# A change to a kernel

A Trainium2 kernel in Tile. Each change is traced through the code before it is run; then its result is given, and at the end why.

## The inputs

From the reference program:

~~~python
D_MODEL = 1024
BATCH = 1
SEQ = 1024
DEPTH = 1
CTX_LEN = 256
GRID_W = 64
CHUNK = 128
ROWS_PER_CHUNK = CHUNK // GRID_W
MIX_W = D_MODEL
S5_W = D_MODEL // 4
GM_W = MIX_W - S5_W
GM_HEAD_DIM = 128
GM_HEADS = GM_W // GM_HEAD_DIM
S5_GROUP = 16
S5_GROUPS = S5_W // S5_GROUP
S5_STATE = 64
IN_COLS = S5_W + 2 * GM_W
N_EXPERTS = 16
CAPACITY_FACTOR = 2
D_FF = 2816
ALPHA = (2.0 * DEPTH) ** 0.25
BETA = (8.0 * DEPTH) ** -0.25
LN_EPS = 1e-6
kernel_name = 'hybrid_gmlp_s5_ecmoe_prefix_dit_block'
_first_inputs = setup_inputs
_narrow_inputs = setup_inputs
~~~

The reference program's inputs, by name, type and shape:

~~~text
x: float32 [1, 1024, 1024]
c: float32 [1, 1024]
ctx: float32 [1, 256, 1024]
c_ctx: float32 [1024]
w_ada: float32 [1, 1024, 6144]
b_ada: float32 [1, 6144]
w_in: float32 [1, 1024, 1792]
gm_ws: float32 [1, 6, 128, 128]
gm_bs: float32 [1, 6, 128]
s5_a_re: float32 [1, 2, 16, 64]
s5_a_im: float32 [1, 2, 16, 64]
s5_log_step: float32 [1, 2, 16]
s5_b_re: float32 [1, 2, 16, 64, 16]
s5_b_im: float32 [1, 2, 16, 64, 16]
s5_c_re: float32 [1, 2, 16, 16, 64]
s5_c_im: float32 [1, 2, 16, 16, 64]
s5_d: float32 [1, 16, 16]
s5_w_glu: float32 [1, 256, 256]
s5_b_glu: float32 [1, 256]
w_out: float32 [1, 1024, 1024]
ln1_g: float32 [1, 1024]
ln1_b: float32 [1, 1024]
w_router: float32 [1, 1024, 16]
moe_w_gate: float32 [1, 16, 1024, 2816]
moe_w_up: float32 [1, 16, 1024, 2816]
moe_w_down: float32 [1, 16, 2816, 1024]
ln2_g: float32 [1, 1024]
ln2_b: float32 [1, 1024]
~~~

## The kernel

This version passes the check below. Parts that the changes do not touch are left out, as marked.

~~~python
import math
from contextlib import ExitStack
import concourse.bass as bass
import concourse.tile as tile
from concourse import mybir
from concourse._compat import with_exitstack
F32 = mybir.dt.float32
F32R = mybir.dt.float32r
BF = mybir.dt.bfloat16
I32 = mybir.dt.int32
AF = mybir.ActivationFunctionType
OP = mybir.AluOpType
PSUM = bass.MemoryType.PSUM
D = 1024
SEQ = 1024
NT = SEQ // 128
E = 16
DFF = 2816
ALPHA = 2.0 ** 0.25
LN_EPS = 1e-6
MAGIC = 12582912.0
PI = math.pi
PPE = 33
PULL0 = 12
PULL1 = 2
PULL2 = 4
AHEAD = 4
SMALL = [("ident", 128), ("combo", 130), ("before", 128), ("cc", 16), ("b_ada", 48), ("gm_bs", 6), ("b_glu", 2),
         ("w_router", 128), ("dcol", 8), ("id2", 16), ("tidx", 8), ("pidx", 1), ("slots", 128)]
def bc(ap, shape):
    return ap.to_broadcast(shape)
class S5:
    def __init__(self, nc, pool, psum, psum_tr, ident, id2, dcol):
        self.nc, self.ps, self.ptr = nc, psum, psum_tr
        self.ident, self.id2, self.dcol = ident, id2, dcol
        self.half = [pool, pool]
    def more(self, pool):
        self.half[1] = pool
    def t(self, name, *shape, tag=None, q=0):
        return self.half[q % 2].tile([128, *shape], F32, name=name, tag=tag or name)
# ... lines 41 to 54 left out
    def cmul(self, o, a, b, t):
        v = self.nc.vector
        v.tensor_tensor(t[0], a[0], b[0], OP.mult)
        v.tensor_tensor(t[1], a[1], b[1], OP.mult)
        v.tensor_tensor(t[2], a[0], b[1], OP.mult)
        v.tensor_tensor(t[3], a[1], b[0], OP.mult)
        v.tensor_tensor(o[0], t[0], t[1], OP.subtract)
        v.tensor_tensor(o[1], t[2], t[3], OP.add)
    def powers(self, out, base, n, t, sq):
# ... lines 64 to 68 left out
        k, i, cur = 2, 0, base
        while k < n:
            nxt = (sq[0][:, :, i:i + 1], sq[1][:, :, i:i + 1])
            self.cmul(nxt, cur, cur, [x[:, :, 0:1] for x in t])
            m = min(k, n - k)
            self.cmul([o[:, :, k:k + m] for o in out], [o[:, :, 0:m] for o in out],
                      [bc(x, [128, 16, m]) for x in nxt], [x[:, :, 0:m] for x in t])
            cur, k, i = nxt, k + m, i + 1
            yield
        return cur
    def flip(self, out, src, n, order):
        for c in range(2):
            o = out[c].rearrange("p (q d r) k -> p q d r k", q=4, d=2)
            s = src[c].rearrange("p (q d r) k -> p q d r k", q=4, d=2)
            for d in range(2):
                x = s[:, :, d, :, 0:n]
                self.nc.vector.tensor_copy(o[:, :, d], x if order[d] > 0 else x[:, :, :, ::-1])
    def load(self, src):
        self.par = self.t("par", 4, 160, tag="z0").rearrange("p a b -> p (a b)")
        self.nc.sync.dma_start(self.par[:, 0:560], src[:, 0:560])
    def load_c(self, src):
        self.pc = self.t("pc", 512)
        self.nc.sync.dma_start(self.pc, src[:, 560:1072])
    def params(self):
# ... lines 93 to 141 left out
        v.tensor_tensor(y, lm, ai, OP.mult)
        v.tensor_tensor(x, x, y, OP.subtract)
        v.tensor_tensor(fi, x, inv, OP.mult)
        yield
        self.bb = (self.t("bbr", 16, 16), self.t("bbi", 16, 16))
        self.bz = (self.t("bzr", 16, 32), self.t("bzi", 16, 32))
        self.cmul(self.bb, (bc(fr[:, :, None], [128, 16, 16]), bc(fi[:, :, None], [128, 16, 16])), (br, bi), t4)
        for i in range(2):
            v.memset(self.bz[i], 0.0)
            for gp in range(2):
                rows = slice(64 * gp, 64 * gp + 64)
                v.tensor_scalar(self.bz[i][rows, :, 16 * gp:16 * gp + 16], self.bb[i][rows], -1.0 if i else 1.0, None,
                                op0=OP.mult)
        yield
# ... lines 156 to 158 left out
        v.tensor_tensor(self.r8, x, x, OP.mult)
        yield from self.powers(pw, [x[:, :, None] for x in lam], 9, t4, sq)
        self.pa = [self.t(f"pa{i}", 16, 9) for i in range(2)]
        self.pb = [self.t(f"pb{i}", 16, 8) for i in range(2)]
# ... lines 163 to 178 left out
        yield
        w8 = yield from self.powers(pw, ph, 16, t4, sq)
        self.eb = [self.t(f"eb{i}", 16, 16) for i in range(2)]
        self.flip(self.eb, pw, 16, (1, -1))
# ... lines 183 to 186 left out
        for c in range(2):
            v.tensor_copy(b16[c], w16[c])
        yield from self.powers(pw, b16, 10, t4, sq)
        self.ea = [self.t(f"ea{i}", 16, 10) for i in range(2)]
        self.flip(self.ea, pw, 10, (1, -1))
    def tmps(self, *shape):
        n = 1
        for s in shape:
            n *= s
        r = []
        for i in range(2):
            x = self.t(f"tmp{i}", 640, tag=f"tmp{i}")[:, 0:n]
            if len(shape) == 3:
                x = x.rearrange("p (a b c) -> p a b c", a=shape[0], b=shape[1])
            elif len(shape) == 2:
                x = x.rearrange("p (a b) -> p a b", a=shape[0])
            r.append(x)
        return r
    def cmul2(self, o, a, b, t, conj=False):
        v = self.nc.vector
        v.tensor_tensor(t[0], a[0], b[0], OP.mult)
        v.tensor_tensor(t[1], a[1], b[1], OP.mult)
        yield
        v.tensor_tensor(o[0], t[0], t[1], OP.add if conj else OP.subtract)
        v.tensor_tensor(t[0], a[0], b[1], OP.mult)
        yield
        v.tensor_tensor(t[1], a[1], b[0], OP.mult)
        v.tensor_tensor(o[1], t[0], t[1], OP.subtract if conj else OP.add)
        yield
    def lift_b(self, q):
        c = slice(4 * q, 4 * q + 4)
        sh = [128, 4, 8, 16]
        self.bl = [self.t(f"bl{i}", 4, 8, 16, tag=f"bp{i}", q=q) for i in range(2)]
        yield from self.cmul2(self.bl, [bc(x[:, c, :, None], sh) for x in self.pb],
                              [bc(x[:, c, None, :], sh) for x in self.bb], self.tmps(4, 8, 16))
    def turn_b(self):
        self.blT = [self.t(f"blT{i}", 4, 128) for i in range(2)]
        for i in range(2):
            ps = self.ptr()
            for k in range(4):
                self.nc.tensor.transpose(ps[:, k * 128:(k + 1) * 128], self.bl[i][:, k].rearrange("p j h -> p (j h)"),
                                         self.ident)
            self.nc.scalar.activation(self.blT[i].rearrange("p c x -> p (c x)"), ps, AF.Copy)
    def lift_c(self, q):
        c = slice(4 * q, 4 * q + 4)
        sh = [128, 4, 9, 16]
        cri = [self.pc[:, 256 * i:256 * i + 256].rearrange("p (c h) -> p c h", h=16) for i in range(2)]
        self.cx = [self.t(f"cx{i}", 4, 9, 16, q=q) for i in range(2)]
        yield from self.cmul2(self.cx, [bc(x[:, c, :, None], sh) for x in self.pa],
                              [bc(x[:, c, None, :], sh) for x in cri], self.tmps(4, 9, 16))
    def phasors(self, q):
        c = slice(4 * q, 4 * q + 4)
        sh = [128, 4, 10, 16]
        e = [self.t(f"e{i}", 4, 160) for i in range(2)]
        yield from self.cmul2([x.rearrange("p c (a b) -> p c a b", a=10) for x in e],
                   [bc(x[:, c, :, None], sh) for x in self.ea], [bc(x[:, c, None, :], sh) for x in self.eb],
                   self.tmps(4, 10, 16))
        self.e = e
    def toeplitz(self, q, dma, tz):
        nc, v = self.nc, self.nc.vector
        t0 = self.t("t0", 2, 16, 16)[0:32]
        ps = self.ptr()
        for d in range(2):
            for r in range(2):
                cc = d * 2 + r
                for i in range(2):
                    nc.tensor.matmul(ps[0:32, cc * 128:(cc + 1) * 128], self.bz[i][:, 4 * q + cc, :],
                                     self.cx[i][:, cc, d:d + 8, :].rearrange("p b h -> p (b h)"),
                                     start=(i == 0), stop=(i == 1))
        x = ps.rearrange("p (d r b h) -> p d r b h", d=2, r=2, b=8)[0:32]
        nc.scalar.activation(t0[:, :, 7:15, :], x[:, 0], AF.Copy)
        nc.scalar.activation(t0[:, :, 0:7, :], x[:, 1, :, 0:7], AF.Copy)
        nc.scalar.activation(t0[:, :, 15, :], x[:, 1, :, 7], AF.Copy)
        yield "pause"
        v.tensor_tensor(t0[:, :, 7], t0[:, :, 7], t0[:, :, 15], OP.add)
        for r in range(2):
            v.scalar_tensor_tensor(t0[:, r, 7, :], self.id2[0:32], self.dcol[0:32, 2 * q + r:2 * q + r + 1],
                                   t0[:, r, 7, :], op0=OP.mult, op1=OP.add)
        yield "pause"
        dma(tz[q], t0.rearrange("p r b h -> p (r b h)"))
        yield "pause"
        yield "pause"
        self.T = self.t("T", 2, 2, 128, q=q)
        for gp in range(2):
            o = tz[q, 16 * gp:16 * gp + 16]
            dma(self.T[:, :, gp], bass.AP(tensor=o.tensor, offset=o.offset, ap=[[16, 8], [512, 16], [256, 2], [1, 128]]))
    def drive(self, q, u, mm):
        nc, v = self.nc, self.nc.vector
        self.z = [self.t(f"z{i}", 4, 160) for i in range(2)]
        ps = []
        for d in range(2):
            for i in range(2):
                p = (self.ptr if d else mm)()
                ps.append(p[:, 0:320].rearrange("p (r n) -> p r n", r=2))
                for r in range(2):
                    for gp in range(2):
                        rows = slice(gp * 64, gp * 64 + 64)
                        g = 4 * q + 2 * r + gp
                        w = self.blT[i][:, d * 2 + r, rows]
                        if d == 0:
                            nc.tensor.matmul(p[rows, r * 160:r * 160 + 160], w, u[:, g, :], start=True, stop=True)
                        else:
                            nc.tensor.matmul(p[rows, r * 160:r * 160 + 128], w, u[:, g, 32:160], start=True,
                                             stop=True)
                            nc.tensor.matmul(p[rows, r * 160 + 128:r * 160 + 160], w, u[:, g, 0:32], start=True,
                                             stop=True)
            yield "pause"
        for d in range(2):
            c = slice(2 * d, 2 * d + 2)
            yield from self.cmul2([x[:, c] for x in self.z], [x[:, c] for x in self.e], ps[2 * d:2 * d + 2],
                                  self.tmps(2, 160), conj=True)
    def scan(self, q):
        v = self.nc.vector
        for i in range(2):
            for c in range(4):
                z = self.z[i][:, c]
                if c >= 2:
                    z = z[:, ::-1]
                if c % 2 == 0:
                    yield
                v.tensor_tensor_scan(z, bc(self.r8[:, 4 * q + c:4 * q + c + 1], [128, 160]), z, 0.0, OP.mult, OP.add)
        self.P = [self.t(f"P{i}", 4, 128, tag=f"bp{i}", q=q) for i in range(2)]
        for d in range(2):
            c = slice(2 * d, 2 * d + 2)
            n = slice(31, 159) if d == 0 else slice(1, 129)
            er, ei = (x[:, c, n] for x in self.e)
            zr, zi = (x[:, c, n] for x in self.z)
            t = self.tmps(2, 128)
            yield
            v.tensor_tensor(t[0], er, zr, OP.mult)
            v.tensor_tensor(t[1], ei, zi, OP.mult)
            v.tensor_tensor(self.P[0][:, c], t[0], t[1], OP.subtract)
            yield
            v.tensor_tensor(t[0], er, zi, OP.mult)
            v.tensor_tensor(t[1], ei, zr, OP.mult)
            v.scalar_tensor_tensor(self.P[1][:, c], t[0], -1.0, t[1], op0=OP.mult, op1=OP.subtract)
    def read(self, q, u, mm, P, T, cx):
        nc = self.nc
        out = [mm(), mm()]
        for r in range(2):
            o = [ps[:, r * 128:(r + 1) * 128] for ps in out]
            for gp in range(2):
                g = 2 * r + gp
                nc.tensor.matmul(o[gp], u[:, 4 * q + g, 32:160], T[:, r, gp, :], start=True, stop=False)
            for d in range(2):
                cc = d * 2 + r
                for i in range(2):
                    for gp in range(2):
                        rows = slice(gp * 64, gp * 64 + 64)
                        nc.tensor.matmul(o[gp], P[i][rows, cc, :],
                                         cx[i][rows, cc, 1 - d:9 - d, :].rearrange("p b h -> p (b h)"),
                                         start=False, stop=(d == 1 and i == 1))
        return [ps[:, 0:256].rearrange("p (r i h) -> p r i h", r=2, i=8) for ps in out]
@with_exitstack
def block_kernel(ctx: ExitStack, tc: tile.TileContext, a: dict, out: bass.AP):
    nc = tc.nc
    v, act, pe, pool = nc.vector, nc.scalar, nc.tensor, nc.gpsimd
    dram = ctx.enter_context(tc.tile_pool(name="dram", bufs=1, space=bass.MemoryType.DRAM))
    K = ctx.enter_context(tc.tile_pool(name="consts", bufs=1))
    S_ = ctx.enter_context(tc.tile_pool(name="slots", bufs=1))
    ctx.enter_context(tc.manual_schedule())
    pp = tc.tile_pool(name="psum", bufs=1, space=PSUM)
    banks = {"pool": pp.__enter__(), "mm": 4, "tr": 2, "ac": 2}
    def bank(name):
        return banks["pool"].tile([128, 512], F32, name=name, bufs=banks[name])
    def mm():
        return bank("mm")
    def trp():
        return bank("tr")
    def acp():
        return bank("ac")
    x_d = a["x"].rearrange("(t p) d -> t p d", p=128)
    mix_d = dram.tile([NT, 128, 768], F32, name="mix_d")
    n2_d = dram.tile([SEQ, D], F32, name="n2_d")
    tz_d = dram.tile([4, 32, 512], F32, name="tz_d")
    g_d = dram.tile([2, D], F32, name="g_d")
    acc_d = dram.tile([SEQ, D], F32, name="acc_d")
# ... lines 364 to 366 left out
    for h in range(1, 6):
        for _ in range(2 if h < 4 else 1):
            ada_at[pair] = len(src)
            src += [a["w_ada"][8 + 2 * pair], a["w_ada"][9 + 2 * pair]]
            pair += 1
        if h < 5:
            w_at[h + 1] = len(src)
            src.append(a["w_in"][h + 2])
    wo_at = len(src)
    src += [a["w_out"][i] for i in (1, 2, 3, 0)]
    n_pre = len(src)
    seq = []
    for e in range(E):
        for n in range(6):
            g = 2 if n < 5 else 1
            b = e * PPE + n * 6
            seq += [(e, n, "g", j, b + j) for j in range(g)]
# ... lines 384 to 388 left out
    raw = {}
    state = {"next": 0}
    def load_next():
        i = state["next"]
        if i >= len(src):
            return
        if i < 8:
            t = S_.tile([128, 2048], F32, name="rawa", tag="big", bufs=8)
        else:
            tag = "raw" if i < n_pre else ("raw", "wh", "wl")[(i - n_pre) % 3]
            t = S_.tile([128, 2048], F32, name="raw", tag=tag, bufs=2)
        nc.sync.dma_start(t, src[i])
        raw[i] = t
        state["next"] = i + 1
    sp = K.tile([128, a["small"].shape[1]], F32, name="sp")
    nc.sync.dma_start(sp, a["small"])
    off = {}
    o = 0
    for name, w in SMALL:
        off[name] = sp[:, o:o + w]
        o += w
    ident, combo, before = off["ident"], off["combo"], off["before"]
    bcol = off["b_ada"].rearrange("p (c o) -> p c o", o=1)
    w_r = off["w_router"].rearrange("p (k e) -> p k e", e=E)
    mhalf = K.tile([128, 8], F32, name="mhalf")
    v.memset(mhalf, -0.5)
    def stats(x, st, mv, rstd, w=512):
        for i in range(x.shape[1] // w):
            v.bn_stats(st[:, i], x[:, i * w:(i + 1) * w])
        v.bn_aggr(mv, st)
        pool.tensor_scalar(rstd, mv[:, 1:2], LN_EPS, None, op0=OP.add)
        pool.tensor_tensor(rstd, rstd, mhalf[:, 0:1], OP.pow)
    def open_pool(name, side=None):
        c = tc.tile_pool(name=name, bufs=1, side=side) if side else tc.tile_pool(name=name, bufs=1)
        return c, c.__enter__()
    def close(c):
        c.__exit__(None, None, None)
    def row_stats(x):
        st = K.tile([128, 2, 6], F32, name="st", bufs=3)
        mv = K.tile([128, 2], F32, name="mv", bufs=3)
        rstd = K.tile([128, 1], F32, name="rstd", bufs=3)
        stats(x, st, mv, rstd)
        return mv, rstd
    pa, A_ = open_pool("s5", "right")
    px, X_ = open_pool("tokens", "right")
    pw, W_ = open_pool("workA")
    s5 = S5(nc, A_, acp, trp, ident, off["id2"], off["dcol"])
    s5.load(a["s5par"])
    items = [("c", t) for t in range(2)] + [("x", t) for t in range(NT)]
    NI = len(items)
    tok, turned, xm = {}, {}, {}
    def tok_load(i):
        if i >= NI:
            return
        kind, t = items[i]
        xt = X_.tile([128, D], F32, name="xt", bufs=3)
        nc.sync.dma_start(xt, x_d[t] if kind == "x" else a["ctx"][t * 128:(t + 1) * 128])
        tok[i] = [xt, None]
    def tok_stats(i):
        if i < NI:
            tok[i][1] = row_stats(tok[i][0])
    def tok_norm(i):
        if i < NI:
            xt, (mv, rstd) = tok[i]
            v.tensor_scalar(xt, xt, mv[:, 0:1], rstd, op0=OP.subtract, op1=OP.mult)
    def tok_turn(i):
        if i >= NI:
            return
        xt = tok.pop(i)[0]
        turned[i] = []
        for half in range(2):
            p = trp()
            for c in range(4):
                k = 4 * half + c
                pe.transpose(p[:, c * 128:(c + 1) * 128], xt[:, k * 128:(k + 1) * 128], ident)
            turned[i].append(p)
    def take(i):
        kind, t = items[i]
        s = slice(t % 2 * 128, t % 2 * 128 + 128)
        return [x[:, :, s] for x in xm[kind, t // 2]]
    def tok_mod(i):
# ... lines 470 to 472 left out
        if t % 2 == 0:
            xm[kind, t // 2] = [S_.tile([128, 8, 256], F32R, name=n, tag="big", bufs=8) for n in ("xmH", "xmL")]
        mod = mod1[:, :, 0 if kind == "x" else 1]
        hi, lo = take(i)
        for half, p in enumerate(turned.pop(i)):
            t = X_.tile([128, 4, 128], F32, name="xmt", bufs=2)
            for c in range(4):
                k = 4 * half + c
                act.activation(t[:, c], p[:, c * 128:(c + 1) * 128], AF.Identity, scale=mod[:, 8 + k:9 + k],
                               bias=mod[:, k:k + 1])
            s = slice(4 * half, 4 * half + 4)
            act.activation(hi[:, s], t, AF.Copy)
            v.tensor_tensor(lo[:, s], t, hi[:, s].bitcast(F32), OP.subtract)
    def ada_piece(i, p):
        t = raw[i].rearrange("p (k n) -> p k n", k=8)
        for r in range(2):
            for c in range(4):
                k = 2 * c + r
                pe.matmul(p[32 * c:32 * c + 32], s_t[:, k, :], t[:, k, :], start=(r == 0), stop=(r == 1),
                          tile_position=(0, 32 * c))
    def ada_pair(i, pl, tag, bufs):
        p = mm()
        ada_piece(i, p[:, 0:256])
        ada_piece(i + 1, p[:, 256:512])
        rows = pl.tile([128, 512], F32, name="arow", tag=tag, bufs=bufs)
        act.activation(rows, p, AF.Copy)
        return rows
    def conv_w(i):
        h = S_.tile([128, 8, 256], F32R, name="wh", bufs=2)
        l = S_.tile([128, 8, 256], F32R, name="wl", bufs=2)
        t = raw[i].rearrange("p (k n) -> p k n", k=8)
        act.activation(h, t, AF.Copy)
        v.tensor_tensor(l, t, h.bitcast(F32), OP.subtract)
        return h, l
    def proj(p, xh, xl, w):
        for k in range(8):
            pe.matmul(p, xh[:, k], w[0][:, k], start=(k == 0), stop=False)
            pe.matmul(p, xh[:, k], w[1][:, k], start=False, stop=False)
            pe.matmul(p, xl[:, k], w[0][:, k], start=False, stop=(k == 7))
    zk = A_.tile([128, 8, 256], F32, name="zk")
    def z_s5(i):
        kind, t = items[i]
        if kind == "c":
            t += 6
        p = mm()
        proj(p[:, 0:256], *take(i), ws5)
        z = X_.tile([128, 256], F32, name="zs5", bufs=2)
        act.activation(z, p[:, 0:256], AF.Copy)
        pool.dma_start(zk[t * 16:(t + 1) * 16], z)
    def by_group(q, t, s):
        act.activation(t[s], zk.rearrange("p j (g h) -> p g j h", h=16)[s, 4 * q:4 * q + 4, ::-1], AF.Copy)
        return t.rearrange("p g j h -> p g (j h)")
    ctx_done, lat_done = [], []
    def s5_flow():
        yield from s5.params()
        while not ctx_done:
            yield "pause"
        U = A_.tile([128, 16, 160], F32, name="U")
        c = slice(96, 128)
        for q2 in range(2):
            zts = [by_group(2 * q2 + q, A_.tile([128, 4, 8, 16], F32, name="zt", tag=f"bp{q}"), c) for q in range(2)]
            yield "pause"
            p = trp()
            for g in range(8):
                pe.transpose(p[:, g * 32:(g + 1) * 32], zts[g // 4][c, g % 4], ident[c, c])
            act.activation(U[:, 8 * q2:8 * q2 + 8, 0:32], p[:, 0:256].rearrange("p (g c) -> p g c", g=8), AF.Copy)
        yield from s5.lift_b(0)
        yield from s5.lift_c(0)
        yield "pause"
        s5.turn_b()
        yield from s5.phasors(0)
        yield "pause"
        yield from s5.toeplitz(0, act.dma_start, tz_d)
        while not lat_done:
            yield "pause"
        for g4 in range(4):
            zt = by_group(g4, H_.tile([128, 4, 8, 16], F32, name="zt", bufs=2), slice(0, 128))
            yield "pause"
            p = trp()
            for g in range(4):
                pe.transpose(p[:, g * 128:(g + 1) * 128], zt[:, g], ident)
            act.activation(U[:, 4 * g4:4 * g4 + 4, 32:160], p.rearrange("p (g c) -> p g c", g=4), AF.Copy)
        yk = A_.tile([128, 8, 256], F32, name="yk", tag="zk")
        yield "pause"
        for q in range(4):
            yield from s5.drive(q, U, acp)
            yield from s5.scan(q)
            now = s5.P, s5.T, s5.cx
            if q < 3:
                yield from s5.lift_b(q + 1)
            yield "pause"
            r = s5.read(q, U, acp, *now)
            for gp in range(2):
                o = yk.rearrange("p i (g h) -> p g i h", g=16)[:, 4 * q + gp:4 * q + 4:2]
                act.activation(o, r[gp], AF.Gelu_apprx_tanh)
            yield
            if q < 3:
                yield from s5.lift_c(q + 1)
                s5.turn_b()
                yield from s5.phasors(q + 1)
                yield "pause"
                yield from s5.toeplitz(q + 1, act.dma_start, tz_d)
        yield "pause"
        gT = A_.tile([128, 2, SEQ], F32, name="gT", tag="U")
        for ch in range(2):
            for b in range(2):
                p = trp()
                for c in range(4):
                    pe.transpose(p[:, c * 128:(c + 1) * 128], yk[:, 4 * b + c, ch * 128:(ch + 1) * 128], ident)
                o = gT[:, ch].rearrange("p (k i) -> p i k", i=8)[:, 4 * b:4 * b + 4]
                act.activation(o, p.rearrange("p (i k) -> p i k", i=4), AF.Copy)
            yield "pause"
        while not heads_last:
            yield "pause"
        sH.append(S_.tile([128, 2, SEQ], F32R, name="sH", tag="wh", bufs=2))
        sL.append(S_.tile([128, 2, SEQ], F32R, name="sL", tag="wl", bufs=2))
        for b in range(2):
            for ch in range(2):
                p = acp()
                s = slice(512 * b, 512 * b + 512)
                for k in range(2):
                    pe.matmul(p, wglu[:, k, ch * 128:(ch + 1) * 128], gT[:, k, s], start=(k == 0), stop=(k == 1))
                sg = H_.tile([128, 512], F32, name="sg", tag="zt", bufs=2)
                act.activation(sg, p, AF.Sigmoid, bias=off["b_glu"][:, ch:ch + 1], scale=1.0)
                v.tensor_tensor(sg, sg, gT[:, ch, s], OP.mult)
                act.activation(sH[0][:, ch, s], sg, AF.Copy)
                v.tensor_tensor(sL[0][:, ch, s], sg, sH[0][:, ch, s].bitcast(F32), OP.subtract)
                yield "pause"
    sH, sL, heads_last = [], [], []
    flow = s5_flow()
    def pull(n):
        for _ in range(n):
            if next(flow, None) == "pause":
                break
    for _ in range(8):
        load_next()
    tok_load(0)
    load_next()
    tok_load(1)
    load_next()
    tok_load(2)
    s5.load_c(a["s5par"])
    s_t = K.tile([128, 8, 32], F32, name="s_t")
    v.memset(s_t, 0.0)
    act.activation(s_t[:, :, 0:2], off["cc"].rearrange("p (k c) -> p k c", c=2), AF.Silu)
    mod1 = K.tile([128, 16, 2], F32, name="mod1")
    mod2 = K.tile([128, 16], F32, name="mod2")
    pull(PULL0)
    tok_stats(0)
    pull(1)
    tok_norm(0)
    tok_stats(1)
    pull(1)
    tok_norm(1)
    cols1 = acp()
    ws = W_.tile([128, 6, 128], F32, name="ws")
    for i in range(0, 8, 2):
        rows = ada_pair(i, X_, "xmt", 2)
        for c in range(4):
            k = 2 * i + c
            pe.matmul(cols1[:, 2 * k:2 * k + 2], rows[:, c * 128:(c + 1) * 128], combo[:, 0:2], start=True, stop=True)
    tok_turn(0)
    tok_load(3)
    c1 = cols1[:, 0:32].rearrange("p (c o) -> p c o", o=2)
    v.tensor_tensor(mod1, c1, bc(bcol[:, 0:16], [128, 16, 2]), OP.add)
    v.tensor_scalar(mod1[:, 8:16], mod1[:, 8:16], 1.0, None, op0=OP.add)
    ws5 = conv_w(8)
# ... lines 640 to 642 left out
    live, stored = {}, []
    def head_a(h, t):
        p = mm()
        proj(p[:, 0:256], *take(t + 2), wc)
        uv = W_.tile([128, 256], F32, name="uv", bufs=4)
        act.activation(uv, p[:, 0:256], AF.Gelu_apprx_tanh)
        st = W_.tile([128, 1, 6], F32, name="hst", bufs=4)
        mv = W_.tile([128, 2], F32, name="hmv", bufs=4)
        rstd = W_.tile([128, 1], F32, name="hrstd", bufs=4)
        stats(uv[:, 128:256], st, mv, rstd, 128)
        live[h, t] = uv, mv, rstd
    def head_n(h, t):
        uv, mv, rstd = live[h, t]
        v.tensor_scalar(uv[:, 128:256], uv[:, 128:256], mv[:, 0:1], rstd, op0=OP.subtract, op1=OP.mult)
    def head_b(h, t):
        uv = live.pop((h, t))[0]
        p = mm()
        pe.matmul(p[:, 0:128], ws[:, h, :], uv[:, 128:256], start=True, stop=True)
        m = W_.tile([128, 128], F32, name="mixu", bufs=4)
        v.scalar_tensor_tensor(m, p[:, 0:128], off["gm_bs"][:, h:h + 1], uv[:, 0:128], op0=OP.add, op1=OP.mult)
        stored.append((mix_d[t, :, h * 128:(h + 1) * 128], m))
    units = [(h, t) for h in range(6) for t in range(NT)]
    NU = len(units)
    def unit(i):
        if i < NU:
            head_a(*units[i])
        if 1 <= i <= NU:
            head_n(*units[i - 1])
        if 3 <= i:
            act.dma_start(*stored.pop(0))
        if 2 <= i <= NU + 1:
            head_b(*units[i - 2])
    arows = {}
    def ada_a(n):
        arows[n] = ada_pair(ada_at[n], H_, "arow", 1)
        load_next()
        load_next()
    def ada_b(n):
        rows = arows.pop(n)
        p = mm()
        if n in (0, 1, 6, 7):
            pe.matmul(p[0:1], combo[:, 0:1], rows, start=True, stop=True)
            act.activation(rows[0:1], p[0:1], AF.Copy)
            act.dma_start(g_d[n // 6:n // 6 + 1, 512 * (n % 2):512 * (n % 2) + 512], rows[0:1])
            return
        for c in range(4):
            pe.matmul(p[:, 2 * c:2 * c + 2], rows[:, c * 128:(c + 1) * 128], combo[:, 0:2], start=True, stop=True)
        j = 4 * (n - 2)
        m = mod2[:, j:j + 4]
# ... lines 692 to 695 left out
    def load_row(i, row, b):
        nc.sync.dma_start(row, bc(g_d[i:i + 1], [128, D]))
        nc.sync.dma_start(b, bc(a["b_ada"][0:1, 2048 + 3072 * i:3072 + 3072 * i], [128, D]))
    wo = {}
    def conv_wo(i):
        t = raw[wo_at + i].rearrange("p (k n) -> p k n", k=2)
        h, l = [S_.tile([128, 2, D], F32R, name=n, tag="big", bufs=8) for n in ("woH", "woL")]
        act.activation(h, t, AF.Copy)
        v.tensor_tensor(l, t, h.bitcast(F32), OP.subtract)
        k = 2 * ((i + 1) % 4)
        wo[k] = h[:, 0], l[:, 0]
        wo[k + 1] = h[:, 1], l[:, 1]
    tok_mod(0)
    for i in range(NI + 1):
# ... lines 710 to 723 left out
        if i == 4:
            ctx_done.append(1)
        if i == NI - 1:
            wn = conv_w(10)
            load_next()
        pull(1 if i < 3 else PULL1)
    lat_done.append(1)
    close(px)
    ph, H_ = open_pool("s5more", "right")
    s5.more(H_)
    wglu = H_.tile([128, 2, 256], F32, name="wglu")
    nc.sync.dma_start(wglu, a["w_glu"])
    n_ada = 0
    for i in range(NT, NU):
# ... lines 738 to 740 left out
        unit(i)
        if h < 4 and t in (0, 3) or h >= 4 and t == 0:
            ada_a(n_ada)
            n_ada += 1
        if n_ada - 1 in arows and t in (1, 4):
            ada_b(n_ada - 1)
        if t == 6 and h + 1 < 6:
            wn = conv_w(w_at[h + 1])
            load_next()
        if h == 5:
            heads_last.append(1)
            if t in (2, 4, 6):
                conv_wo(t // 2 - 1)
                load_next()
        pull(PULL2)
    for i in range(3):
        unit(NU + i)
    for _ in flow:
        pass
    conv_wo(3)
    close(ph)
    close(pa)
    close(pw)
    pb, B_ = open_pool("phaseB")
    lg = K.tile([128, NT, E], F32, name="lg")
    loaded = {}
    def b_load(t):
        ml = B_.tile([128, 768], F32, name="ml", bufs=3)
        nc.sync.dma_start(ml, mix_d[t])
        xt = B_.tile([128, D], F32, name="xr", bufs=3)
        nc.sync.dma_start(xt, x_d[t])
        loaded[t] = ml, xt
    mixT = {}
    def b_tr(t):
        ml = loaded[t][0]
        mh = B_.tile([128, 6, 128], F32R, name="mh", bufs=2)
        mL = B_.tile([128, 6, 128], F32R, name="mL", bufs=2)
        for c0, n in ((0, 4), (4, 2)):
            p = trp()
            for c in range(n):
                pe.transpose(p[:, c * 128:(c + 1) * 128], ml[:, (c0 + c) * 128:(c0 + c + 1) * 128], ident)
            x = p[:, 0:n * 128].rearrange("p (c k) -> p c k", c=n)
            act.activation(mh[:, c0:c0 + n], x, AF.Copy)
            v.tensor_tensor(mL[:, c0:c0 + n], x, mh[:, c0:c0 + n].bitcast(F32), OP.subtract)
        mixT[t] = mh, mL
    live_r, live_n, live_h = {}, {}, {}
    def b_mm(t):
        mh, mL = mixT.pop(t)
        s = slice(t * 128, (t + 1) * 128)
        out = []
        for half in range(2):
            n = slice(512 * half, 512 * half + 512)
            p = mm()
            for i, k in enumerate((2, 3, 4, 5, 6, 7, 0, 1)):
                xh, xl = (sH[0][:, k, s], sL[0][:, k, s]) if k < 2 else (mh[:, k - 2], mL[:, k - 2])
                wh, wl = wo[k]
                pe.matmul(p, xh, wh[:, n], start=(i == 0), stop=False)
                pe.matmul(p, xh, wl[:, n], start=False, stop=False)
                pe.matmul(p, xl, wh[:, n], start=False, stop=(i == 7))
            out.append(p)
        return out
    def b_res(t, half, p):
        if half == 0:
            live_r[t] = [B_.tile([128, D], F32, name="r", bufs=2), None]
        r = live_r[t][0]
        n = slice(512 * half, 512 * half + 512)
        v.tensor_tensor(r[:, n], p[half], g1row[:, n], OP.mult)
        if half:
            v.scalar_tensor_tensor(r, loaded.pop(t)[1], ALPHA, r, op0=OP.mult, op1=OP.add)
            live_r[t][1] = row_stats(r)
    def b_ln(t):
        r, (mv, rstd) = live_r[t]
        v.scalar_tensor_tensor(r, r, mv[:, 0:1], l1g, op0=OP.subtract, op1=OP.mult)
        v.scalar_tensor_tensor(r, r, rstd, l1b, op0=OP.mult, op1=OP.add)
        st = B_.tile([128, D], F32, name="accst", bufs=2)
        act.activation(st, r, AF.Copy, scale=ALPHA)
        pool.dma_start(acc_d[t * 128:(t + 1) * 128], st)
        live_r[t][1] = row_stats(r)
    def b_norm(t):
        r, (mv, rstd) = live_r.pop(t)
        n2 = B_.tile([128, D], F32, name="n2", bufs=2)
        v.tensor_scalar(n2, r, mv[:, 0:1], rstd, op0=OP.subtract, op1=OP.mult)
        pool.dma_start(n2_d[t * 128:(t + 1) * 128], n2)
        live_n[t] = n2
    def b_route_a(t):
        n2 = live_n.pop(t)
        hT = B_.tile([128, 8, 128], F32, name="hT", bufs=2)
        for half in range(2):
            p = trp()
            for c in range(4):
                k = 4 * half + c
                pe.transpose(p[:, c * 128:(c + 1) * 128], n2[:, k * 128:(k + 1) * 128], ident)
            for c in range(4):
                k = 4 * half + c
# ... lines 835 to 837 left out
    def b_route_b(t):
        hT = live_h.pop(t)
        p = acp()
        for k in range(8):
            pe.matmul(p[:, 0:E], hT[:, k], w_r[:, k], start=(k == 0), stop=(k == 7))
        act.activation(lg[:, t], p[:, 0:E], AF.Copy)
    b_load(0)
    g1row = B_.tile([128, D], F32, name="g1row")
    brow = B_.tile([128, D], F32, name="brow")
    load_row(0, g1row, brow)
    b_load(1)
    l1g = B_.tile([128, D], F32, name="l1g")
    l1b = B_.tile([128, D], F32, name="l1b")
    nc.sync.dma_start(l1g, bc(a["lnrows"][0:1], [128, D]))
    nc.sync.dma_start(l1b, bc(a["lnrows"][1:2], [128, D]))
    b_load(2)
    for _ in range(3):
# ... lines 855 to 880 left out
    C_ = ctx.enter_context(tc.tile_pool(name="phaseC", bufs=1))
    banks = {"pool": ctx.enter_context(tc.tile_pool(name="psumC", bufs=1, space=PSUM)), "mm": 3, "tr": 2, "ac": 2,
# ... lines 883 to 885 left out
    mx = C_.tile([128, NT, 1], F32, name="mx")
    aff = C_.tile([128, NT, E], F32, name="aff")
    v.tensor_reduce(mx[:, :, 0], lg, axis=mybir.AxisListType.X, op=OP.max)
    v.tensor_tensor(aff, lg, bc(mx, [128, NT, E]), OP.subtract)
    act.activation(aff, aff, AF.Exp)
    v.tensor_reduce(mx[:, :, 0], aff, axis=mybir.AxisListType.X, op=OP.add)
    v.reciprocal(mx, mx)
    v.tensor_tensor(aff, aff, bc(mx, [128, NT, E]), OP.mult)
    aux = C_.tile([128, NT, E, 5], BF, name="aux")
    res = C_.tile([128, NT, E], F32, name="res")
# ... lines 896 to 903 left out
    slots = off["slots"]
    ones1 = C_.tile([128, 1], BF, name="ones1")
    v.memset(ones1, 1.0)
    route = {}
    def route_flow(e):
        row = C_.tile([128, NT, 128], F32, name="affrow", bufs=1)
# ... lines 910 to 917 left out
        for c in range(NT):
            gt = C_.tile([128, NT + 1, 128], BF, name="gt", bufs=2)
# ... lines 920 to 928 left out
        rk = C_.tile([128, NT], F32, name="rk", bufs=1)
        v.tensor_copy(rk, p[:, 0:NT])
        oh = C_.tile([128, NT, 128], BF, name="oh", bufs=1)
# ... lines 932 to 937 left out
        ax = C_.tile([128, 8], F32, name="ax", bufs=2)
        v.tensor_copy(ax[:, 0:5], p[:, 0:5])
        idx = C_.tile([128, 1], I32, name="idx", bufs=2)
# ... lines 941 to 943 left out
        xg = C_.tile([128, D], F32, name="xg", bufs=1)
# ... lines 945 to 948 left out
        XH = C_.tile([128, 8, 128], F32R, name="XH", bufs=2)
        XL = C_.tile([128, 8, 128], F32R, name="XL", bufs=2)
        for half in range(2):
# ... lines 952 to 955 left out
            t = C_.tile([128, 4, 128], F32, name="xgt", tag="arow", bufs=2)
# ... lines 957 to 967 left out
    def conv_next():
# ... lines 969 to 972 left out
        if (cpos[0] - 1) % 6 < 4:
            h, l = [S_.tile([128, 2048], F32R, name=n, tag="big", bufs=8) for n in ("eh", "el")]
        else:
            h, l = [C_.tile([128, 2048], F32R, name=n, tag="more", bufs=4) for n in ("eh", "el")]
# ... lines 977 to 980 left out
    def hidden_t(n):
        hs = cur.pop(("hid", n))
        nk = 4 if n < 5 else 2
        p = trp()
        for c in range(nk):
            pe.transpose(p[:, c * 128:(c + 1) * 128], hs[:, c * 128:(c + 1) * 128], ident)
        tH = C_.tile([128, 512], F32R, name="tH", bufs=2)
        tL = C_.tile([128, 512], F32R, name="tL", bufs=2)
        act.activation(tH[:, 0:nk * 128], p[:, 0:nk * 128], AF.Copy)
        v.tensor_tensor(tL[:, 0:nk * 128], p[:, 0:nk * 128], tH[:, 0:nk * 128].bitcast(F32), OP.subtract)
        cur["t", n] = tH, tL
# ... lines 992 to 996 left out
    for _ in range(AHEAD - 3):
        conv_next()
    g2row = C_.tile([128, D], F32, name="g2row")
    brow = C_.tile([128, D], F32, name="brow", tag="yt")
# ... lines 1001 to 1004 left out
    for i, (e, n, kind, j, _) in enumerate(seq):
# ... lines 1006 to 1015 left out
        if kind in "gu":
# ... lines 1017 to 1028 left out
            if k == 7 and kind == "g":
                hs = C_.tile([128, 512], F32, name="hs", bufs=2)
# ... lines 1031 to 1036 left out
        else:
# ... lines 1038 to 1051 left out
            if n == 5:
                if e == 0:
                    v.tensor_tensor(g2row, g2row, brow, OP.add)
                yt = C_.tile([128, D], F32, name="yt", bufs=1)
# ... lines 1056 to 1066 left out
    l2g = C_.tile([128, D], F32, name="l2g", tag="affrow")
    l2b = C_.tile([128, D], F32, name="l2b", tag="xg")
# ... lines 1069 to 1073 left out
    for t in range(NT):
        r = S_.tile([128, 2 * D], F32, name="fin", tag="big", bufs=8)[:, 0:D]
# ... lines 1076 to 1078 left out
    for t in range(NT + 1):
        if t < NT:
            st = C_.tile([128, 2, 6], F32, name="fst", bufs=3)
            mv = C_.tile([128, 2], F32, name="fmv", bufs=3)
            rstd = C_.tile([128, 1], F32, name="frstd", bufs=3)
# ... lines 1084 to 1091 left out
def kernel(**inputs):
# ... lines 1093 to 1100 left out
    def kp(w):
        return w.reshape(-1, 128, w.shape[1]).transpose(1, 0, 2)
    def split(w, n):
        p, k, m = w.shape
        return w.reshape(p, k, m // n, n).transpose(2, 0, 1, 3).reshape(m // n, p, k * n)
# ... lines 1106 to 1121 left out
    def cols(m):
        m = m.reshape(2, 4, 2, 2, 64, *m.shape[3:])
        m = _np.moveaxis(m, (3, 4, 1, 0, 2), (0, 1, 2, 3, 4))
        return m.reshape(128, -1)
# ... lines 1126 to 1137 left out
    id2[0:32] = _np.tile(_np.eye(16, dtype=f32), (2, 1))
# ... lines 1139 to 1173 left out
    for name, x in arr.items():
        x = con(x)
        arrays[f"in_{name}"] = x
        args[name] = nc.dram_tensor(f"in_{name}", x.shape, _mybir.dt.from_np(x.dtype), kind="ExternalInput").ap()
    o = nc.dram_tensor("out_0", (1, SEQ, D), _mybir.dt.float32, kind="ExternalOutput").ap()
# ... lines 1179 to 1183 left out
~~~

## The check

Each version is built for the chip and then run in the instruction-level simulator with its race detector on. The run must end, and the outputs must be finite and agree with the reference within bounds. A version can fail by a data race, a semaphore race, a deadlock, NaN or inf, wrong values, a read of memory that it has not written, or a refusal by the build. The simulator fills memory that was never written with NaN and refuses most reads of bytes that still belong to an earlier tile. Tile gives a tile its slot at its first write; tiles of one tag take their slots in the order in which the code first writes them, while other ready work may be reordered; a deadlock over slots is found when the kernel is built.

## Change 1, to the kernel above

~~~diff
--- before.py
+++ after.py
@@ -23,7 +23,7 @@
 PPE = 33
 PULL0 = 12
 PULL1 = 2
-PULL2 = 4
+PULL2 = 2, 2
 AHEAD = 4
 SMALL = [("ident", 128), ("combo", 130), ("before", 128), ("cc", 16), ("b_ada", 48), ("gm_bs", 6), ("b_glu", 2),
          ("w_router", 128), ("dcol", 8), ("id2", 16), ("tidx", 8), ("pidx", 1), ("slots", 128)]
@@ -202,14 +202,15 @@
                 x = x.rearrange("p (a b) -> p a b", a=shape[0])
             r.append(x)
         return r
-    def cmul2(self, o, a, b, t, conj=False):
+    def cmul2(self, o, a, b, shape, conj=False):
         v = self.nc.vector
+        t = self.tmps(*shape)
         v.tensor_tensor(t[0], a[0], b[0], OP.mult)
         v.tensor_tensor(t[1], a[1], b[1], OP.mult)
-        yield
         v.tensor_tensor(o[0], t[0], t[1], OP.add if conj else OP.subtract)
+        yield
+        t = self.tmps(*shape)
         v.tensor_tensor(t[0], a[0], b[1], OP.mult)
-        yield
         v.tensor_tensor(t[1], a[1], b[0], OP.mult)
         v.tensor_tensor(o[1], t[0], t[1], OP.subtract if conj else OP.add)
         yield
@@ -218,7 +219,7 @@
         sh = [128, 4, 8, 16]
         self.bl = [self.t(f"bl{i}", 4, 8, 16, tag=f"bp{i}", q=q) for i in range(2)]
         yield from self.cmul2(self.bl, [bc(x[:, c, :, None], sh) for x in self.pb],
-                              [bc(x[:, c, None, :], sh) for x in self.bb], self.tmps(4, 8, 16))
+                              [bc(x[:, c, None, :], sh) for x in self.bb], (4, 8, 16))
     def turn_b(self):
         self.blT = [self.t(f"blT{i}", 4, 128) for i in range(2)]
         for i in range(2):
@@ -233,14 +234,14 @@
         cri = [self.pc[:, 256 * i:256 * i + 256].rearrange("p (c h) -> p c h", h=16) for i in range(2)]
         self.cx = [self.t(f"cx{i}", 4, 9, 16, q=q) for i in range(2)]
         yield from self.cmul2(self.cx, [bc(x[:, c, :, None], sh) for x in self.pa],
-                              [bc(x[:, c, None, :], sh) for x in cri], self.tmps(4, 9, 16))
+                              [bc(x[:, c, None, :], sh) for x in cri], (4, 9, 16))
     def phasors(self, q):
         c = slice(4 * q, 4 * q + 4)
         sh = [128, 4, 10, 16]
         e = [self.t(f"e{i}", 4, 160) for i in range(2)]
         yield from self.cmul2([x.rearrange("p c (a b) -> p c a b", a=10) for x in e],
                    [bc(x[:, c, :, None], sh) for x in self.ea], [bc(x[:, c, None, :], sh) for x in self.eb],
-                   self.tmps(4, 10, 16))
+                   (4, 10, 16))
         self.e = e
     def toeplitz(self, q, dma, tz):
         nc, v = self.nc, self.nc.vector
@@ -290,11 +291,11 @@
                                              stop=True)
                             nc.tensor.matmul(p[rows, r * 160 + 128:r * 160 + 160], w, u[:, g, 0:32], start=True,
                                              stop=True)
-            yield "pause"
+        yield "pause"
         for d in range(2):
             c = slice(2 * d, 2 * d + 2)
             yield from self.cmul2([x[:, c] for x in self.z], [x[:, c] for x in self.e], ps[2 * d:2 * d + 2],
-                                  self.tmps(2, 160), conj=True)
+                                  (2, 160), conj=True)
     def scan(self, q):
         v = self.nc.vector
         for i in range(2):
@@ -312,14 +313,15 @@
             er, ei = (x[:, c, n] for x in self.e)
             zr, zi = (x[:, c, n] for x in self.z)
             t = self.tmps(2, 128)
-            yield
             v.tensor_tensor(t[0], er, zr, OP.mult)
             v.tensor_tensor(t[1], ei, zi, OP.mult)
             v.tensor_tensor(self.P[0][:, c], t[0], t[1], OP.subtract)
             yield
+            t = self.tmps(2, 128)
             v.tensor_tensor(t[0], er, zi, OP.mult)
             v.tensor_tensor(t[1], ei, zr, OP.mult)
             v.scalar_tensor_tensor(self.P[1][:, c], t[0], -1.0, t[1], op0=OP.mult, op1=OP.subtract)
+            yield
     def read(self, q, u, mm, P, T, cx):
         nc = self.nc
         out = [mm(), mm()]
@@ -523,11 +525,23 @@
         act.activation(t[s], zk.rearrange("p j (g h) -> p g j h", h=16)[s, 4 * q:4 * q + 4, ::-1], AF.Copy)
         return t.rearrange("p g j h -> p g (j h)")
     ctx_done, lat_done = [], []
-    def s5_flow():
+    ready, read = [], []
+    def lifted(q):
+        yield from s5.lift_b(q)
+        yield from s5.lift_c(q)
+        while q and not scanned[q - 1:]:
+            yield "pause"
+        s5.turn_b()
+        yield from s5.phasors(q)
+        yield "pause"
+        yield from s5.toeplitz(q, act.dma_start, tz_d)
+        ready.append((s5.T, s5.cx))
+    def lift_flow():
         yield from s5.params()
         while not ctx_done:
             yield "pause"
         U = A_.tile([128, 16, 160], F32, name="U")
+        u.append(U)
         c = slice(96, 128)
         for q2 in range(2):
             zts = [by_group(2 * q2 + q, A_.tile([128, 4, 8, 16], F32, name="zt", tag=f"bp{q}"), c) for q in range(2)]
@@ -536,42 +550,44 @@
             for g in range(8):
                 pe.transpose(p[:, g * 32:(g + 1) * 32], zts[g // 4][c, g % 4], ident[c, c])
             act.activation(U[:, 8 * q2:8 * q2 + 8, 0:32], p[:, 0:256].rearrange("p (g c) -> p g c", g=8), AF.Copy)
-        yield from s5.lift_b(0)
-        yield from s5.lift_c(0)
-        yield "pause"
-        s5.turn_b()
-        yield from s5.phasors(0)
-        yield "pause"
-        yield from s5.toeplitz(0, act.dma_start, tz_d)
+        yield from lifted(0)
         while not lat_done:
             yield "pause"
-        for g4 in range(4):
-            zt = by_group(g4, H_.tile([128, 4, 8, 16], F32, name="zt", bufs=2), slice(0, 128))
+        for q in range(1, 4):
+            while len(read) < q - 1:
+                yield "pause"
+            yield from lifted(q)
+    u, scanned = [], []
+    def s5_flow():
+        while not lat_done or not u:
             yield "pause"
-            p = trp()
-            for g in range(4):
-                pe.transpose(p[:, g * 128:(g + 1) * 128], zt[:, g], ident)
-            act.activation(U[:, 4 * g4:4 * g4 + 4, 32:160], p.rearrange("p (g c) -> p g c", g=4), AF.Copy)
+        U = u[0]
+        for q2 in range(2):
+            zts = [by_group(2 * q2 + q, H_.tile([128, 4, 8, 16], F32, name="zt", bufs=2), slice(0, 128))
+                   for q in range(2)]
+            yield "pause"
+            for q in range(2):
+                p = trp()
+                for g in range(4):
+                    pe.transpose(p[:, g * 128:(g + 1) * 128], zts[q][:, g], ident)
+                g4 = 8 * q2 + 4 * q
+                act.activation(U[:, g4:g4 + 4, 32:160], p.rearrange("p (g c) -> p g c", g=4), AF.Copy)
         yk = A_.tile([128, 8, 256], F32, name="yk", tag="zk")
         yield "pause"
         for q in range(4):
+            while len(ready) <= q:
+                yield "pause"
             yield from s5.drive(q, U, acp)
             yield from s5.scan(q)
-            now = s5.P, s5.T, s5.cx
-            if q < 3:
-                yield from s5.lift_b(q + 1)
+            scanned.append(q)
+            P = s5.P
             yield "pause"
-            r = s5.read(q, U, acp, *now)
+            r = s5.read(q, U, acp, P, *ready[q])
+            read.append(q)
             for gp in range(2):
                 o = yk.rearrange("p i (g h) -> p g i h", g=16)[:, 4 * q + gp:4 * q + 4:2]
                 act.activation(o, r[gp], AF.Gelu_apprx_tanh)
             yield
-            if q < 3:
-                yield from s5.lift_c(q + 1)
-                s5.turn_b()
-                yield from s5.phasors(q + 1)
-                yield "pause"
-                yield from s5.toeplitz(q + 1, act.dma_start, tz_d)
         yield "pause"
         gT = A_.tile([128, 2, SEQ], F32, name="gT", tag="U")
         for ch in range(2):
@@ -599,11 +615,12 @@
                 v.tensor_tensor(sL[0][:, ch, s], sg, sH[0][:, ch, s].bitcast(F32), OP.subtract)
                 yield "pause"
     sH, sL, heads_last = [], [], []
-    flow = s5_flow()
-    def pull(n):
-        for _ in range(n):
-            if next(flow, None) == "pause":
-                break
+    flows = [lift_flow(), s5_flow()]
+    def pull(*n):
+        for f, k in zip(flows, n):
+            for _ in range(k):
+                if next(f, None) == "pause":
+                    break
     for _ in range(8):
         load_next()
     tok_load(0)
@@ -752,11 +769,11 @@
             if t in (2, 4, 6):
                 conv_wo(t // 2 - 1)
                 load_next()
-        pull(PULL2)
+        pull(*PULL2)
     for i in range(3):
         unit(NU + i)
-    for _ in flow:
-        pass
+    for _ in flows[1]:
+        pull(9)
     conv_wo(3)
     close(ph)
     close(pa)
~~~

### Trace

1. The diff in order.
- `PULL2` becomes `2, 2`.
- `cmul2` takes a shape and calls `self.tmps` twice, and its first yield moves (tags tmp0, tmp1).
- `lift_b`, `lift_c`, `phasors` and `drive` pass shapes.
- The pause in `drive` leaves the `d` loop (banks ac, tr).
- `scan` takes fresh tmps after its yield and gains a final yield.
- `s5_flow` splits into `lifted`, `lift_flow` and `s5_flow`, joined by the lists `ready`, `read`, `scanned` and `u` (tags bp0/1, cx0/1, e0/1, blT0/1, T, t0, zt, U, zk).
- `pull` steps both generators, and the final drain changes.

2. tmp0/tmp1 have one slot each, because `tmps` always uses `half[0]` with the pool's bufs=1. Can the other flow take the tag while a product is unread? In `cmul2`, t[0] and t[1] are written, then consumed by `o[0]`, all before `yield`. The second `self.tmps` pair is written and consumed before the second yield. In `scan`, `t = self.tmps(2, 128)` is followed by two mults and the subtract, then a yield, then a new pair read by `scalar_tensor_tensor` before the final yield. No tmp is live over a yield, which closes it. The shapes hold too: (4,10,16) is exactly 640 floats, (2,160) is 320, (4,8,16) is 512.

3. Vector operands: `o[0]` now precedes `a[0]*b[1]`. Does o alias a or b? In `drive` o is z, a is e, b is PSUM. In the lifts o is bl, cx or e, with inputs pb, pa, ea, eb, bb, pc. Different tiles, and the old code also wrote o[0] before reading a[0] again. Each multiply in `drive` has one PSUM input (b) and one SBUF input, within the Trainium skill's limit of one PSUM tensor input for VectorE.

4. e0/e1, one slot, and the attribute `self.e`. Does `phasors(q+1)` overwrite e while `drive(q)` or `scan(q)` reads it? `lifted(1)` runs lift_b and lift_c, then sits in `while q and not scanned[q - 1:]`. For q=1 this is `scanned[0:]`, empty until `scanned.append(0)` after the whole of scan(0). For q=3, `scanned[2:]` needs three entries. For q=0 the loop is skipped and no drive has begun, since drive waits on `len(ready) <= 0`. The same gate covers `turn_b`, so blT is not replaced before drive(q-1)'s matmuls are issued.

5. bp0/bp1 are shared by bl(q) and P(q) in half q%2. Trips:
- q=0: the ctx `zt` tiles sit in A_ tag bp0/bp1. For each q2 both are transposed before the next pair, then bl(0) follows.
- q=1: bl(1) goes to H_ while scan(0) writes P(0) in A_. `s5.more(H_)` runs after `lat_done.append(1)` with no pull between, so half[1] is H_.
- q=2: bl(2) in A_ needs P(0) finished; `while len(read) < 1` holds until read(0) is emitted.
- q=3: `len(read) < 2` needs read(1), the reader of P(1).
The opposite direction: P(q) is first written in scan(q), after `ready[q]`, and so after turn_b(q) read bl(q). No cycle over slots arises.

6. cx and T by half: could cx(2) be written before read(0)? It is behind the same `read` gate. `self.cx` becomes cx(q+1) while read(q) is pending, but `ready.append((s5.T, s5.cx))` saved the pair for q, and `*ready[q]` passes T then cx, the order `read(..., P, T, cx)` expects. `self.bl` is set only by lift_b(q) and consumed by turn_b(q) in the same generator. t0 and z0/z1 are each used by one flow in order; par, tagged z0, is loaded before and read in `params`, which ends before ready[0]. Parts of params are left out, but it still completes first in lift_flow.

7. PSUM. `drive` holds 2 ac and 2 tr banks across yields: all four banks of those two tags. Does the other flow ask for one meanwhile? During drive(q) the lift flow can only be in lift_b/lift_c(q+1), which use no bank, or at the `scanned` gate before turn_b and toeplitz. Units and the printed `ada_b` and `ada_pair` use `mm`, 4 banks; the rest of `ada_b` is partly left out. Every `trp()` in turn_b, toeplitz and the U transposes is drained before a yield. The reads take two acp banks and Gelu follows without a yield. In each drive matmul, `start=True, stop=True` writes closed groups, so dropping the pause between d=0 and d=1 changes no accumulation.

8. U. `u.append(U)` comes before U's first write. Can s5_flow use unwritten columns? It writes 32:160 itself: `by_group(2*q2+q)` reads groups 4*(2*q2+q), and g4 = 8*q2+4*q matches (0, 4, 8, 12). Columns 0:32 are read in drive(0), behind ready[0], which follows both ctx copies. The two zt tiles fit bufs=2, and both are transposed before the next pair is written.

9. zk. The ctx read covers partitions 96..127, which x tiles 6 and 7 later overwrite through `z_s5`. Does the read stay earlier? `params`' printed yields and `powers`, which uses `cmul`, are untouched, and `pull(n)` with one number zips only `flows[0]`. The ctx stage therefore comes at the same pull as before, and the passing order carries over. yk (tag zk) is first written by Gelu after read(0), when both ctx and latent readers are issued. gT (tag U) is written after read(3).

10. Names: `scanned` and `u` are bound after the definition of `lifted` but before any `pull`. `read` is a local list, and `s5.read` is an attribute, so no clash is seen in printed lines.

11. Host termination and drain. `for _ in flows[1]: pull(9)` advances lift_flow by up to nine steps after each step of s5_flow. If s5_flow waits for ready[q], lift moves; if lift waits for scanned or read, s5_flow moves. At q=3 lift needs read 1 and scanned 2, s5 needs ready[3] only after read(2): no circular wait. `heads_last` is filled in h=5. lift_flow must be exhausted after ready[3], before `close(ph)` and `close(pa)`.

12. sH/sL take tags wh/wl, bufs=2, only after heads_last. No `conv_w` runs in h=5 (`h + 1 < 6`), so the slot needed is h=4's. head_a(4,7) was already issued. A different pace of the flow cannot move this before the gate.

13. Weighing: no fault followed from any step. The riskiest new access is lift_b/lift_c of q+1 running inside drive/scan of q, with shared tmp, bp, cx and e slots; it is closed by tmps never crossing a yield and by `while len(read) < q - 1` together with the `scanned` gate. What remains open is the left-out lines. The forecast is a pass.

Verdict before the run: it passes the check (chance of passing: 90 in 100).

### Result

The version passed the check.

## Why change 1 passed

A near version deadlocked:

~~~text
DeadlockException: Deadlock detected!
Tile raw_1953 (needed by I-1954, InstDMACopy from kernel.py::400) is waiting for a slot of tag 'raw' (without tag= or offset=, a tile's tag is its name) of pool 'slots' (bufs=2); all of that tag's slots are held by raw_1766, raw_1768.
Tile tmp0_1903 (needed by I-1905, InstTensorTensor from kernel.py::207) is waiting for a slot of tag 'tmp0' (without tag= or offset=, a tile's tag is its name) of pool 's5' (bufs=1); all of that tag's slots are held by tmp0_1899.
If the tiles on a line above must be live at the same time, raise bufs= for their tag or give some of them another tag.
  line 1194, in kernel: with _tile.TileContext(nc) as tc:
~~~

From that version to this one:

~~~diff
--- before.py
+++ after.py
@@ -203,12 +203,13 @@
             r.append(x)
         return r
-    def cmul2(self, o, a, b, t, conj=False):
+    def cmul2(self, o, a, b, shape, conj=False):
         v = self.nc.vector
+        t = self.tmps(*shape)
         v.tensor_tensor(t[0], a[0], b[0], OP.mult)
         v.tensor_tensor(t[1], a[1], b[1], OP.mult)
-        yield
         v.tensor_tensor(o[0], t[0], t[1], OP.add if conj else OP.subtract)
+        yield
+        t = self.tmps(*shape)
         v.tensor_tensor(t[0], a[0], b[1], OP.mult)
-        yield
         v.tensor_tensor(t[1], a[1], b[0], OP.mult)
         v.tensor_tensor(o[1], t[0], t[1], OP.subtract if conj else OP.add)
@@ -219,5 +220,5 @@
         self.bl = [self.t(f"bl{i}", 4, 8, 16, tag=f"bp{i}", q=q) for i in range(2)]
         yield from self.cmul2(self.bl, [bc(x[:, c, :, None], sh) for x in self.pb],
-                              [bc(x[:, c, None, :], sh) for x in self.bb], self.tmps(4, 8, 16))
+                              [bc(x[:, c, None, :], sh) for x in self.bb], (4, 8, 16))
     def turn_b(self):
         self.blT = [self.t(f"blT{i}", 4, 128) for i in range(2)]
@@ -234,5 +235,5 @@
         self.cx = [self.t(f"cx{i}", 4, 9, 16, q=q) for i in range(2)]
         yield from self.cmul2(self.cx, [bc(x[:, c, :, None], sh) for x in self.pa],
-                              [bc(x[:, c, None, :], sh) for x in cri], self.tmps(4, 9, 16))
+                              [bc(x[:, c, None, :], sh) for x in cri], (4, 9, 16))
     def phasors(self, q):
         c = slice(4 * q, 4 * q + 4)
@@ -241,5 +242,5 @@
         yield from self.cmul2([x.rearrange("p c (a b) -> p c a b", a=10) for x in e],
                    [bc(x[:, c, :, None], sh) for x in self.ea], [bc(x[:, c, None, :], sh) for x in self.eb],
-                   self.tmps(4, 10, 16))
+                   (4, 10, 16))
         self.e = e
     def toeplitz(self, q, dma, tz):
@@ -295,5 +296,5 @@
             c = slice(2 * d, 2 * d + 2)
             yield from self.cmul2([x[:, c] for x in self.z], [x[:, c] for x in self.e], ps[2 * d:2 * d + 2],
-                                  self.tmps(2, 160), conj=True)
+                                  (2, 160), conj=True)
     def scan(self, q):
         v = self.nc.vector
@@ -313,12 +314,13 @@
             zr, zi = (x[:, c, n] for x in self.z)
             t = self.tmps(2, 128)
-            yield
             v.tensor_tensor(t[0], er, zr, OP.mult)
             v.tensor_tensor(t[1], ei, zi, OP.mult)
             v.tensor_tensor(self.P[0][:, c], t[0], t[1], OP.subtract)
             yield
+            t = self.tmps(2, 128)
             v.tensor_tensor(t[0], er, zi, OP.mult)
             v.tensor_tensor(t[1], ei, zr, OP.mult)
             v.scalar_tensor_tensor(self.P[1][:, c], t[0], -1.0, t[1], op0=OP.mult, op1=OP.subtract)
+            yield
     def read(self, q, u, mm, P, T, cx):
         nc = self.nc
~~~

The change lets two generators emit Vector work in turn while both use the tags `tmp0` and `tmp1`, which have one slot each because `self.t(f"tmp{i}", 640, tag=f"tmp{i}")` always takes `half[0]`. The easiest break was a temporary still in use across a `yield`. Here `cmul2` runs `t = self.tmps(*shape)`, two products and the `o[0]` line, and only then yields; a second `t = self.tmps(*shape)` serves `o[1]`. `scan` follows the same pattern.

The near version passed `self.tmps(...)` in as an argument and yielded between the first two products and `o[0]`, then used the same pair to the end. `scan` likewise held one pair over its yields. The other flow could then write a new `tmp0` while later instructions of the first flow still had to use the old one. The message shows this: `tmp0_1903`, needed by an `InstTensorTensor`, waits for the only slot, held by `tmp0_1899`. Under `manual_schedule` the holder's remaining uses likely stand behind the waiter in Vector order, so the slot is never released. The wait of `raw_1953` is likely a consequence, through raw tiles whose readers are queued behind the blocked work. The rule comes from the message and the code: under `manual_schedule`, a tile of a one-slot tag that two interleaved flows write and read on one engine must be finished before control changes hands, unless a gate such as `scanned` or `read` keeps the other flow from taking the tag meanwhile.

On a chip. No chip run of this version is shown, and a pass in the simulator leaves that open.

The trace in hindsight. The forecast was right. Step 2 decided it: "No tmp is live over a yield" holds for both halves of `cmul2` and of `scan`. Step 13 named the same access together with the gates.
Step 8 says "both are transposed before the next pair is written"; recounted, groups 0 to 15 are covered in two pairs, which holds.
Step 12 also holds: the test `h + 1 < 6` keeps `conv_w` out of h=5, and `sH` and `sL` are made only after `heads_last` is filled, whatever the pace of the flow.
Step 6 rested on left-out lines of `params`, step 7 on those of `ada_b`, and step 9 on those of `params` and `powers`. The pass settles these doubts for the checker only.

To carry over. When a kernel's instruction stream under `manual_schedule` is split into generators that interleave, check for each one-slot tag used by more than one of them that every tile is written and last read between two yields, or that a gate keeps the other generator from taking the tag meanwhile.
